# A change to a kernel

A Trainium2 kernel in raw Bass. Each change is traced through the code before it is run; then its result is given, and at the end why.

## The inputs

From the reference program:

~~~python
D_MODEL = 1024
BATCH = 1
SEQ = 256
DEPTH = 2
CHUNK = 64
N_MIXERS = 2
MLSTM_HEADS = 4
MLSTM_DK = 128
MLSTM_DV = 256
CONV_W = 4
POOL_WINDOWS = (2, 4, 8, 16)
POOL_GROUPS = 4
POOL_GW = D_MODEL // POOL_GROUPS
MEM_LEN = 256
XATTN_HEADS = 4
XATTN_HD = D_MODEL // XATTN_HEADS
D_FF = 4 * D_MODEL
N_A = (DEPTH + 1) // 2
N_B = DEPTH // 2
ALPHA = (2 * DEPTH) ** 0.25
BETA = (8 * DEPTH) ** -0.25
LN_EPS = 1e-5
DEPTH_2 = 1
N_DIFF_HEADS = 4
DIFF_HEAD_DIM = 64
DIFF_WIDTH = N_DIFF_HEADS * 2 * DIFF_HEAD_DIM
N_MLA_HEADS = 4
MLA_NOPE_DIM = 128
MLA_ROPE_DIM = 64
MLA_QK_DIM = MLA_NOPE_DIM + MLA_ROPE_DIM
MLA_V_DIM = 128
MLA_Q_RANK = 384
MLA_KV_RANK = 256
MLA_WIDTH = N_MLA_HEADS * MLA_V_DIM
MIX_WIDTH = DIFF_WIDTH + MLA_WIDTH
IN_WIDTH = 3 * DIFF_WIDTH + MLA_Q_RANK + MLA_KV_RANK + MLA_ROPE_DIM
IN_SPLITS = [DIFF_WIDTH, 2 * DIFF_WIDTH, 3 * DIFF_WIDTH,
             3 * DIFF_WIDTH + MLA_Q_RANK, 3 * DIFF_WIDTH + MLA_Q_RANK + MLA_KV_RANK]
N_MOD = 6
EPS = 1e-6
def setup_inputs(seed=0):
    out = dict(first_inputs(seed))
    for name, value in second_inputs(seed + 1).items():
        if name != "x":
            out[name + "_2"] = value
    return out
def setup_inputs(seed=0):
    import zlib
    import numpy as np
    out = dict(_drawn_inputs(seed))
    spreads = {}
    factors = {'mlstm_norm_g': 8.0,
     'pool_scale': 8.0,
     'mlp_b1': 6.071,
     'mlp_b2': 3.276,
     'lambda_q1_2': 3.104,
     'g_q_lat_2': 4.933}
    for name, (base, spread) in spreads.items():
        noise = np.random.default_rng([zlib.crc32(name.encode()), seed]).standard_normal(out[name].shape)
        drawn = base * np.exp(spread * noise) if base else spread * noise
        out[name] = __import__('jax').numpy.asarray(drawn.astype(out[name].dtype))
    for name, factor in factors.items():
        out[name] = (out[name] * factor).astype(out[name].dtype)
    return out
~~~

## The kernel

This version passes the check below. Parts that the changes do not touch are left out, as marked.

~~~python
import math
from contextlib import ExitStack
import numpy as np
import concourse.bass as bass
from concourse import mybir
F32 = mybir.dt.float32
F32R = mybir.dt.float32r
ACT = mybir.ActivationFunctionType
ALU = mybir.AluOpType
AX = mybir.AxisListType.X
ALPHA = 4 ** 0.25
LN_EPS = 1e-5
# ... lines 13 to 15 left out
NS = 4
# ... lines 17 to 24 left out
    def add(self, key):
        self.n += 1
        assert self.at.setdefault(key, self.n) == self.n, key
        return self.sem
# ... lines 29 to 34 left out
    def add(self):
        self.n += 1
        return self.sem
# ... lines 38 to 40 left out
    def then_inc(self, sem, by=1):
        return self
    def __getattr__(self, name):
        return lambda *a, **k: self
def chunk_list(I):
# ... lines 46 to 48 left out
    def add(name, src, a, b):
        out.append((name, src, a, b))
# ... lines 51 to 54 left out
    for j in range(4):
        for kh in range(2):
            add(("vo", j, kh), rows(w_in, 4 * kh, 4, 1024 + 512 * j, 1536 + 512 * j), 4, 512)
    for j in range(4):
        add(("mk", j), rows(w_kv, 0, 8, 256 * j, 256 * j + 256), 8, 256)
    for j in range(2):
        for kh in range(2):
            add(("mv", j, kh), rows(w_kv, 4 * kh, 4, 1024 + 512 * j, 1536 + 512 * j), 4, 512)
# ... lines 63 to 103 left out
    for kh, name in enumerate(("gate", "up")):
# ... lines 105 to 123 left out
def build_program(nc, I, out):
    ctx = ExitStack()
    with ctx:
        def sb(name, shape, dt=F32):
            return ctx.enter_context(nc.sbuf_tensor(name, shape, dt))
        def sem(name):
            return ctx.enter_context(nc.semaphore(name))
        counts = []
        def count(name):
            counts.append(Count(sem(name)))
            return counts[-1]
        RAW = [sb(f"raw{i}", [128, CH]) for i in range(NR)]
# ... lines 136 to 141 stand in the diff
        XH, XL = XS[:, :, 0:256], XS[:, :, 256:512]
        with nc.sbuf_tensor("KHL", [128, 4096], F32R) as KHL:
            pass
        KV = sb("KV", [128, 4096])
        FHT = sb("FHT", [128, 1280], F32R)
        FLT = sb("FLT", [128, 1280], F32R)
        with nc.sbuf_tensor("LAT", [128, 8800], F32R) as LAT:
            pass
        AR = sb("AR", [128, 8800])
        FH = [FHT[:, 512 * i:512 * i + 512] for i in range(2)]
        FL = [FLT[:, 512 * i:512 * i + 512] for i in range(2)]
        BV = [sb(f"bv{i}", [128, 1024]) for i in range(2)] + [AR[:, 1024:2048], AR[:, 6144:7168]]
# ... lines 154 to 157 left out
        YB = [ctx.enter_context(nc.psum_tensor(f"YB{i}", [128, 512], F32)) for i in range(4)]
        WB = [ctx.enter_context(nc.psum_tensor(f"WB{i}", [128, 512], F32)) for i in range(4)]
# ... lines 160 to 163 left out
                sm_at[key] = (a, a + n)
                assert a + n <= 416
            a, b = sm_at[key]
            return SM[:, a:b]
        first_quarter = lambda q: RAW[0][:, 512 * q:512 * q + 512].rearrange("p (a b) -> p a b", a=2)
        halves = lambda w: w.rearrange("p (f c) -> p f c", f=2)
        GRAW = PC[:, C_WG:C_WG + 64].rearrange("p (k c) -> p k c", k=8)
# ... lines 171 to 177 stand in the diff
        G = [BV[0][0:4, 256 * n:256 * n + 256] for n in range(4)] + [BV[1][0:4, 0:256]]
        GM = BV[0][:, :].rearrange("p (h c) -> p h c", h=4)
        YH, YL = (w[:, 0:1024].rearrange("p (k c) -> p k c", k=4) for w in (FHT, FLT))
        GH = FH[0][:, :].rearrange("p (k c) -> p k c", k=8)
# ... lines 182 to 187 stand in the diff
        UC = cols("uc", 72)
        MH = cols("mh", 2)
        CACT = cols("cact", 8)
        CT = [S[:, 2 * n:2 * n + 2, :].rearrange("p k c -> p (k c)") for n in range(2)]
        KH, KL_ = (KHL[:, 2048 * n:2048 * n + 2048].rearrange("p (k c) -> p k c", k=8) for n in range(2))
        VMH, VML = (LAT[:, a:a + 2048].rearrange("p (j t c) -> p t j c", j=2, t=2) for a in (2048, 4096))
        TMP = AR[:, 6144:8800]
        QT = [None, None] + [U[:, 0, 512 * n:512 * n + 512] for n in range(2)]
        PART = [U[:, 1, 512 * n:512 * n + 512] for n in range(2)] * 2
        PB = [TMP[:, 1024 + 512 * n:1536 + 512 * n] for n in range(2)]
        PTH, PTL = LAT[:, 8192:8704], LAT[:, 6144:6656]
        WM = TMP[:, 1536:2624]
        CROW = AR[:, 0:1024]
        MS = cols("ms", 48)
        MC = cols("mc", 48)
        GB = AR[:, 6144:8192].rearrange("p (n c) -> p n c", n=2)
        Uf = U[:, :, :].rearrange("p t c -> p (t c)")
        Sf = S[:, :, :].rearrange("p k c -> p (k c)")
        DQ = AR[:, 0:1024].rearrange("p (h c) -> p h c", h=4)
        KD = AR[:, 1024:2048].rearrange("p (h c) -> p h c", h=4)
        DV = AR[:, 3072:4096].rearrange("p (t c) -> p t c", t=2)
        QL = Uf[:, 0:768].rearrange("p (t c) -> p t c", t=2)
        KL = Uf[:, 768:1408].rearrange("p (t c) -> p t c", t=2)
        PTS = [Uf[:, 1536:1920], AR[:, 5504:5888]]
        OTS = [w.rearrange("p (t c) -> p t c", t=2) for w in (AR[:, 5888:6144], BV[1][:, 384:640])]
        E2 = [[Uf[:, 768 * n + 384 * m:768 * n + 384 * m + 384] for m in range(2)] for n in range(2)]
        CS = AR[:, 8192:8704].rearrange("p (n c) -> p n c", n=2)
# ... lines 215 to 221 left out
        LQH, LQL = (w[:, 0:768].rearrange("p (k c) -> p k c", k=3) for w in (FHT, FLT))
        LKH, LKL = (w[:, 768:1280].rearrange("p (k c) -> p k c", k=2) for w in (FHT, FLT))
# ... lines 224 to 226 left out
        TR = BV[1][:, 256:384].rearrange("p (n t c) -> p n t c", n=2, t=2)
        LB = BV[1][:, 640:896].rearrange("p (n c) -> p n c", n=4)
        LAM = cols("lam", 4)
        SECOND = [AR[:, 2048 + 512 * n:2560 + 512 * n] for n in range(2)]
        JX = {"mix": [KV[:, 0:1024], KV[:, 1024:2048]]}
        JX["ffn"] = JX["out"] = [AR[:, 0:1024], AR[:, 1024:2048]]
        SG = [AR[:, 1024 * n:1024 * n + 512] for n in range(2)]
        SU = [AR[:, 1024 * n + 512:1024 * n + 1024] for n in range(2)]
        GS, US = AR[:, 2048:2560], AR[:, 2560:3072]
# ... lines 236 to 239 left out
        mms = [n for n, c in enumerate(chunks) if c[0][0] not in ("ada", "pool") and c[0] not in (("lat", 1), ("lat", 2))]
        N = {c[0]: n for n, c in enumerate(chunks)}
        M = {chunks[n][0]: m for m, n in enumerate(mms)}
        LAT_H, LAT_L = {1: LAT[:, 0:1792], 2: KHL[:, 2048:3968]}, {1: LAT[:, 2048:3840], 2: LAT[:, 4096:6016]}
# ... lines 244 to 258 left out
        act_front, act_mlstm, act_y, act_ln, act_xa, act_mlp, act_pool, act_mix, act_ffn = (
            count("act_" + n) for n in "front mlstm y ln xa mlp pool mix ffn".split())
        dve_zero, dve_front, dve_mlstm, dve_y, dve_ln, dve_xa, dve_mlp, dve_mod, dve_mix, dve_ffn = (
# ... lines 262 to 264 left out
        def tensor(e):
# ... lines 266 to 274 left out
            def fm(m, a, b, off, o, xh=XH, xl=XL, hi=None, lo=None):
                H, L = WH[m % NS], WL[m % NS]
                at = lambda k: slice(k * b + off, k * b + off + 128)
                e.wait_ge(*w_hi[m])
                for k in range(a):
                    if hi:
                        hi(k)
                    e.matmul(o, H[:, at(k)], xh[:, k, :], start=k == 0, stop=False)
                e.wait_ge(*w_lo[m])
                for k in range(a):
                    e.matmul(o, L[:, at(k)], xh[:, k, :], start=False, stop=False)
                for k in range(a):
                    if lo:
                        lo(k)
                    f = e.matmul(o, H[:, at(k)], xl[:, k, :], start=False, stop=k == a - 1)
                return f
            def wide(m, key, fs=(0, 1), joined=True):
                H, L = WH[m % NS], WL[m % NS]
                at = lambda k, f: slice(256 * k + 128 * f, 256 * k + 128 * f + 128)
                def high(f):
                    W = bank(key + (f,))
                    e.wait_ge(*w_hi[m])
                    for k in range(8):
                        e.matmul(W[:, :], H[:, at(k, f)], XS[:, k, :], start=k == 0, stop=False)
                def low(f):
                    W = bank_of[key + (f,)]
                    e.wait_ge(*w_lo[m])
                    for k in range(8):
                        p = e.matmul(W[:, 0:256], L[:, at(k, f)], XH[:, k, :], start=False, stop=k == 7)
                    return p
                for step_ in ((high, low) if joined else ()):
                    for f in fs:
                        p = step_(f)
                for f in (() if joined else fs):
                    high(f)
                    p = low(f)
                return p
            def tm(m, a, b, c0, c1, o, t, k0, start, stop, xh=XH, xl=XL, hi=None, lo=None, pick=None, amid=None,
# ... lines 313 to 315 left out
                H, L = WH[m % NS], WL[m % NS]
                e.wait_ge(*w_hi[m])
                for k in range(a):
                    if hi:
                        hi(k)
                    e.matmul(o, xh[:, k0 + k, tk], pick(H, k), start=start and k == 0, stop=False)
                def low_w():
                    if amid:
                        amid()
                    e.wait_ge(*w_lo[m])
                    for k in range(a):
                        f = e.matmul(o, xh[:, k0 + k, tk], pick(L, k), start=False,
                                     stop=stop and low_last and k == a - 1)
                    return f
                def low_x():
                    for k in range(a):
                        if lo:
                            lo(k)
                        f = e.matmul(o, xl[:, k0 + k, tk], pick(H, k), start=False,
                                     stop=stop and not low_last and k == a - 1)
                    return f
                parts_ = (low_x, low_w) if low_last else (low_w, low_x)
                parts_[0]()
                return parts_[1]()
            def rows(stage, j, names, xs, first, last, free=None, amid=None, ts=(0, 1), stops=((512, 1024),) * 2,
                     opens=False, closes=False):
                ms = [M[n] for n in names]
                for t in ts:
# ... lines 344 to 346 left out
                    for i, (nb, n) in enumerate(order):
# ... lines 348 to 350 left out
                        if amid and t == 1 and i == len(order) - 1:
                            amid()
# ... lines 353 to 368 left out
                for n, m in enumerate(ms):
# ... lines 370 to 414 left out
            def turn(key, src, ks, cnt):
                W = bank(key)
                for n, k in enumerate(ks):
# ... lines 418 to 429 left out
            def first():
                Ws = [YB[f][:, 0:256] for f in range(2)]
                for q in range(4):
                    ks = range(2 * q, 2 * q + 2)
                    e.wait_ge(*act_front["x", q])
                    e.wait_ge(*(dve_front["w", q] if q < 3 else w_hi[0]))
                    blocks(Ws, 0, WH, XH, ks, start=True)
                    gs = range(0 if q == 1 else 2 * q, 2 * q + 2)
                    if q > 0:
                        e.wait_ge(*act_front["gates"])
# ... lines 440 to 442 left out
                    if q > 0:
                        e.wait_ge(*dve_front["gates"])
                        gate(GL, XH, gs)
                    if q > 0:
                        e.wait_ge(*dve_front["x", q - 1])
                        blocks(Ws, 0, WH, XL, range(2 * q - 2, 2 * q))
                        gate(GH, XL, range(2 * q - 2, 2 * q))
                e.wait_ge(*dve_front["x", 3])
# ... lines 451 to 483 left out
            for j in range(4):
                panel("vo", j, pe_front)
                if j == 0:
                    W = bank("uv")
                    e.wait_ge(d_idn, 16)
                    e.wait_ge(*act_front["em"])
# ... lines 490 to 492 left out
            def mt_hi(k):
                if k % 2 == 0:
                    e.wait_ge(*act_mlstm["mt", k // 2])
            def mt_lo(k):
                if k % 2 == 0:
                    e.wait_ge(*dve_mlstm["mt", k // 2])
            def keys(j):
                m = M["mk", j]
                if j > 0:
                    wide(m, ("mk", j), joined=False).then_inc(pe_mlstm.add(("mk", j)))
                    ends[m] = pe_mlstm["mk", j]
                    return
                W = bank(("mk", j))
                for f in range(2):
                    p = fm(m, 8, 256, 128 * f, W[:, 256 * f:256 * f + 256],
                           hi=mt_hi if j == f == 0 else None, lo=mt_lo if j == f == 0 else None)
                p.then_inc(pe_mlstm.add(("mk", j)))
                ends[m] = pe_mlstm["mk", j]
            def head_a(h):
                W = bank(("sw", h))
                e.wait_ge(*act_front["qc", 1])
                e.matmul(W[:, 0:256], QC[:, 4 + h, 0:128], QC[:, h, :], start=True, stop=True)
# ... lines 515 to 532 stand in the diff
            keys(0)
            keys(1)
            head_c(0)
            keys(2)
            head_a(2)
            head_c(1)
            keys(3)
            head_a(3)
            head_c(2)
            def y_turn(q):
                for t in range(2):
                    e.wait_ge(*dve_y["u", 2 * q + 1, t])
                    turn(("y", t, q), lambda k: U[:, t, 128 * k:128 * k + 128], range(4 * q, 4 * q + 4), pe_turn)
# ... lines 546 to 548 left out
            panel("mv", 0, pe_mlstm)
            head_c(3)
            y_turn(0)
            panel("mv", 1, pe_mlstm)
# ... lines 553 to 557 left out
            def ln_turn(s, t, h):
# ... lines 559 to 561 left out
                else:
                    e.wait_ge(*(act_ln if on_act(s, t, h) else dve_ln)["z", s, t, h])
                    for q in (2 * h, 2 * h + 1):
                        turn(("ln", s, t, q), lambda k: U[:, t, 128 * k:128 * k + 128], (2 * q, 2 * q + 1), pe_turn)
# ... lines 566 to 580 left out
            rows("wout", 2, [("wout", 2), ("wout", 3)], [y(2), y(3)], False, True, amid=lambda: ln_turn("00", 0, 0))
            ln_turn("00", 0, 1)
            def xattn(i, s, after):
# ... lines 584 to 594 left out
                def scores(h):
                    W = bank(("xs", i, h))
                    e.wait_ge(*dve_mlstm["mk", 3])
                    e.wait_ge(*act_xa["qh", i, h])
                    H, L = halves(FH[h % 2]), halves(FL[h % 2])
                    for t in range(2):
                        o, tk = W[:, 256 * t:256 * t + 256], slice(128 * t, 128 * t + 128)
                        for f in range(2):
                            e.matmul(o, H[:, f, tk], KH[:, 2 * h + f, :], start=f == 0, stop=False)
                        for f in range(2):
                            e.matmul(o, H[:, f, tk], KL_[:, 2 * h + f, :], start=False, stop=False)
                        e.wait_ge(*dve_xa["ql", i, h])
                        for f in range(2):
                            p = e.matmul(o, L[:, f, tk], KH[:, 2 * h + f, :], start=False, stop=f == 1)
# ... lines 609 to 618 left out
                def values(h):
# ... lines 620 to 624 left out
                    e.wait_ge(*dve_mlstm["mv", 1, 1])
# ... lines 626 to 664 left out
                rows(s_, 2, [("wo", i, 2), ("wo", i, 3)], [x(2), x(3)], False, True, amid=lambda: ln_turn(after, 0, 0))
                ln_turn(after, 0, 1)
            def mlp(i, s, tail=2, amid=None):
# ... lines 668 to 686 left out
                def down(js):
                    rows(f"w2{i}", js[0], [("w2", i, n) for n in js], [x(n) for n in js], js[0] == 0, js[-1] == 15,
                         free if js[0] == 0 else None, amid if js[-1] == 15 else None)
# ... lines 690 to 734 left out
            def latent(name, t, amid=None):
                width, Y, cuts = {"kl": (320, YB[t], ((0, 0, 6), (1, 0, 2))),
# ... lines 737 to 739 left out
                for n, (c, at, a) in enumerate(cuts):
# ... lines 741 to 743 left out
                    H, L = (LAT_H[c], LAT_L[c]) if apart else (WH[m % NS], WL[m % NS])
# ... lines 745 to 906 left out
            def mixed(j, t, amid=None):
                rows("wout2", j, [("wout2", j)], [xo(j)], j == 0, False,
                     (lambda t, nb: (act_mix["dv", nb] if t == 0 else act_mix["ql", nb])) if j == 0 else None,
                     amid, ts=(t,))
# ... lines 911 to 960 left out
            rows("wout2", 4, [("wout2", 1), ("wout2", 3)], [xo(1), xo(3)], False, True, amid=lambda: ln_turn("ffn", 0, 0))
# ... lines 962 to 992 left out
        def scalar(e):
            at, steps_ = [0], Steps(act_own)
            def hi_to(m):
                while at[0] < len(mms) and at[0] <= m:
                    k = at[0]
                    at[0] += 1
                    n = mms[k]
                    name, _, a, b = chunks[n]
                    raw, w = RAW[n % NR], WH[k % NS]
                    e.wait_ge(*(w_gated[n] if name in (("down", 9), ("down", 10)) else landed(n)))
                    if k >= NS:
                        e.wait_ge(*ends.get(k - NS, (act_own, 1)))
                    if name[0] == "qup":
                        for o, s in qup_parts(w, raw):
                            f = e.copy(o, s)
                    else:
                        f = e.copy(w[:, 0:a * b], raw[:, 0:a * b])
                    f.then_inc(w_hi.add(k))
            def wait_own():
                e.wait_ge(*steps_.now())
            def projected():
# ... lines 1014 to 1016 left out
                p.then_inc(act_front.add(("qp", 0)))
            def in_part(j):
# ... lines 1019 to 1021 left out
                p.then_inc(act_front.add(("part", j)))
            for q in range(2):
                e.dma_start(first_quarter(q), I["w_in_first"][:, 2 * q:2 * q + 2, :]).then_inc(d_first[q], 16)
            for q in range(4):
                ks, cs = slice(2 * q, 2 * q + 2), slice(512 * q, 512 * q + 512)
                e.wait_ge(d_xt[q], 16)
                e.copy(XH[:, ks, :], S[:, ks, :]).then_inc(act_front.add(("x", q)))
                if q == 1:
# ... lines 1030 to 1032 left out
                    e.copy(GH[:, :, 32:36], GRAW[:, :, 4:8]).then_inc(act_front.add("gates"))
                if q == 3:
                    e.wait_ge(d_first[q], 16)
                    e.copy(WH[0][:, cs], RAW[0][:, cs]).then_inc(w_hi.add(0))
# ... lines 1037 to 1046 left out
            e.wait_ge(*dve_front["abs"])
            e.activation(G[3], G[2], ACT.Exp, scale=-1.0).then_inc(steps_.add())
            wait_own()
            e.activation(G[4], G[3], ACT.Ln, bias=1.0).then_inc(act_front.add("ln"))
            hi_to(M["vo", 0, 0])
            in_part(2)
            e.wait_ge(*dve_front["bM"])
            e.activation(GT[32:36, :], G[2], ACT.Exp, scale=-1.0).then_inc(act_front.add("em"))
            e.wait_ge(d_cols, 16)
            e.activation(CACT, PC[:, C_C:C_C + 8], ACT.Silu).then_inc(act_front.add("cact"))
            hi_to(M["vo", 0, 1])
            in_part(3)
            hi_to(M["vo", 1, 0])
            e.wait_ge(*dve_zero["v1"])
# ... lines 1061 to 1067 stand in the diff
                    e.wait_ge(d_mem, 16)
                    mem_highs(0, 1)
                for t in range(2):
# ... lines 1071 to 1077 stand in the diff
                    freed["vo", j, t] = act_front["vo", j, t]
                if j == 0 or j == 2:
                    e.wait_ge(*dve_front["conv", j // 2 * 2 + 1])
                    e.activation(QC[:, 2 * j:2 * j + 4, :], QC[:, 2 * j:2 * j + 4, :], ACT.Silu
                                 ).then_inc(act_front.add(("qc", j // 2)))
            e.wait_ge(*pe_front["vo", 3, 1])
            mem_highs(2, 3)
            def key_high(j):
                e.wait_ge(*dve_mlstm["key", j])
                e.copy(KH[:, 2 * j:2 * j + 2, :], KEYS[j % 2]).then_inc(act_mlstm.add(("mk", j)))
            def keys(j):
                hi_to(M["mk", j] + 3)
                if j > 1:
                    key_high(j - 1)
                e.wait_ge(*pe_mlstm["mk", j])
                if j == 0:
                    W = bank_of.get(("mk", j), WB[0])
                    e.copy(KH[:, 2 * j:2 * j + 2, :], halves(W[:, :])).then_inc(act_mlstm.add(("mk", j)))
                    return
                e.wait_ge(*dve_mlstm["mt", 3])
                if j == 3:
                    e.wait_ge(*dve_mlstm["key", 1])
                for f in range(2):
                    p = e.copy(KEYP[j % 2][:, f, :], bank_of.get(("mk", j, f), WB[0])[:, 256:512])
                p.then_inc(act_mlstm.add(("key", j)))
            def head_a(h):
                D = DT[h % 2]
                if h == 0:
                    e.wait_ge(*dve_front["uc"])
                e.wait_ge(*dve_mlstm["d", h])
                e.activation(D[:, 0:256], D[:, 0:256], ACT.Exp, bias=UC[:, h:h + 1])
                e.activation(D[:, 256:384], D[:, 256:384], ACT.Exp, bias=UC[:, 36 + h:37 + h]
                             ).then_inc(act_mlstm.add(("d", h)))
            def head_c(h, amid=None):
                for t in range(2):
                    Y, w = YB[(2 * h + t) % 4], cols(("hc", h, t), 4)
                    if t == 1 and amid:
                        amid()
                    e.wait_ge(*dve_mlstm["den", h, t])
                    e.activation(JK[t], Y[:, 0:256], ACT.Square, scale=w[:, 1:2], accum_out=w[:, 2:3]
                                 ).then_inc(act_mlstm.add(("sq", h, t)))
            def mem_values(j):
                if j == 1:
                    hi_to(M["mv", 1, 1] + 2)
                for t in range(2):
                    W = bank_of.get(("mv", j, t), WB[0])
# ... lines 1124 to 1140 stand in the diff
                    W = bank_of.get(("y", t, q), WB[0])
                    e.wait_ge(*pe_turn["y", t, q])
                    for n in range(4):
                        k = 4 * q + n
                        f = e.activation((XH[:, k] if q else YH[:, k])[:, 128 * t:128 * t + 128],
                                         W[:, 128 * n:128 * n + 128], ACT.Identity,
                                         scale=PC[:, C_NG + k:C_NG + k + 1])
                    f.then_inc(act_y.add(("y", t, q)))
            mem_values(0)
            head_c(3)
# ... lines 1151 to 1155 left out
            def norm(s, g, b, between, amid=None):
                for t in range(2):
                    tk = slice(128 * t, 128 * t + 128)
                    for q in range(4):
# ... lines 1160 to 1163 left out
                        for n, k in enumerate((2 * q, 2 * q + 1)):
# ... lines 1165 to 1171 left out
                        if t == q == 0 and amid:
                            amid()
# ... lines 1174 to 1190 left out
            def pair_out(names, cnt, i):
                for n, name in enumerate(names):
# ... lines 1193 to 1299 left out
            def deviations(s, t):
                e.wait_ge(*dve_ln["mean", s, t])
                e.activation(XH[:, :, 128 * t:128 * t + 128], U[:, t, :].rearrange("p (k c) -> p k c", k=8), ACT.Square,
# ... lines 1303 to 1317 left out
            def rms_half(s, t, h):
                cs = slice(512 * h, 512 * h + 512)
# ... lines 1320 to 1324 left out
            def scaled(s, t, h):
                cs = slice(512 * h, 512 * h + 512)
# ... lines 1327 to 1545 left out
            for h in range(2):
                cs = slice(512 * h, 512 * h + 512)
                e.wait_ge(*dve_ffn["g", 0, h])
                f = e.activation(U[:, 0, cs], U[:, 0, cs], ACT.Identity, scale=r[0])
# ... lines 1550 to 1557 left out
            e.activation(U[:, 1, 0:512], U[:, 1, 0:512], ACT.Identity, scale=r[1]
                         ).then_inc(act_ffn.add(("out", 1)))
            e.wait_ge(*act_ffn["out", 1])
            e.dma_start(out[0, 128:256, 0:512], U[:, 1, 0:512]).then_inc(d_out1, 16)
        def vector(e):
# ... lines 1563 to 1566 left out
            def lo_to(m):
                while at[0] < len(chunks) and at[1] <= m:
                    n = at[0]
                    at[0] += 1
                    name, _, a, b = chunks[n]
                    raw = RAW[n % NR]
                    if name[0] == "ada":
                        e.wait_ge(*landed(n))
                        e.wait_ge(d_crow, 32)
                        for i in range(2):
                            w, c = raw[:, 1024 * i:1024 * i + 1024], 2 * name[1] + i
                            f = e.scalar_tensor_tensor(w, w, 1.0, CROW, ALU.mult, ALU.mult, accum_out=MS[:, c:c + 1])
                        f.then_inc(w_ada.add(n))
                        continue
                    if name in (("pool",), ("lat", 1), ("lat", 2)):
                        continue
                    m_ = at[1]
                    at[1] += 1
                    H, L = WH[m_ % NS], WL[m_ % NS]
                    e.wait_ge(*w_hi[m_])
                    if name[0] == "qup":
                        for (h, s), (l, _) in zip(qup_parts(H, raw), qup_parts(L, raw)):
                            f = e.tensor_tensor(l, s, h.bitcast(F32), ALU.subtract)
                    else:
                        f = e.tensor_tensor(L[:, 0:a * b], raw[:, 0:a * b], H[:, 0:a * b].bitcast(F32), ALU.subtract)
                    f.then_inc(w_lo.add(m_))
            def lo_part(m, c0, c1=None):
                n = mms[m]
                cs = slice(c0, c1 or chunks[n][2] * chunks[n][3])
                e.wait_ge(*w_hi[m])
                f = e.tensor_tensor(WL[m % NS][:, cs], RAW[n % NR][:, cs], WH[m % NS][:, cs].bitcast(F32), ALU.subtract)
# ... lines 1598 to 1604 left out
            e.memset(QP[:, :, 0:3], 0.0).then_inc(dve_zero.add("qp"))
            e.memset(V1[:, :, :, 256:258], 1.0).then_inc(dve_zero.add("v1"))
            e.memset(GT[0:64, :], 0.0).then_inc(dve_zero.add("gt"))
            for q in range(4):
                ks, cs = slice(2 * q, 2 * q + 2), slice(512 * q, 512 * q + 512)
                if q < 3:
                    e.wait_ge(d_first[q], 16)
                    e.tensor_copy(WH[0][:, cs], RAW[0][:, cs]).then_inc(dve_front.add(("w", q)))
                    e.wait_ge(*dve_front["w", q])
                else:
                    e.wait_ge(*w_hi[0])
                e.tensor_tensor(WL[0][:, cs], RAW[0][:, cs], WH[0][:, cs].bitcast(F32), ALU.subtract
                                ).then_inc(w_lo0.add(q) if q < 3 else w_lo.add(0))
                e.wait_ge(*act_front["x", q])
                if q == 1:
                    e.wait_ge(*act_front["gates"])
                    for o, c in ((0, 0), (32, 4)):
                        p = e.tensor_tensor(GL[:, :, o:o + 4], GRAW[:, :, c:c + 4], GH[:, :, o:o + 4].bitcast(F32),
                                            ALU.subtract)
                    p.then_inc(dve_front.add("gates"))
                if q == 3:
                    e.wait_ge(*pe_front["zeros"])
                e.tensor_tensor(XL[:, ks, :], S[:, ks, :], XH[:, ks, :].bitcast(F32), ALU.subtract
                                ).then_inc(dve_front.add(("x", q)))
            at[:] = [1, 1]
            def in_sum(j):
                e.wait_ge(*act_front["part", j])
# ... lines 1632 to 1634 left out
                p.then_inc(dve_front.add(("qp", j)))
                for f in range(2):
                    freed["in", j, f] = dve_front["qp", j]
            def conv(j):
                e.wait_ge(*(dve_front if j else act_front)["qp", j])
                e.wait_ge(*dve_zero["qp"])
                e.wait_ge(d_cols, 16)
                for f in range(2):
# ... lines 1643 to 1650 left out
                    p.then_inc(dve_front.add(("conv", j) if f else ("conv0", j)))
# ... lines 1652 to 1658 left out
            e.scalar_tensor_tensor(G[2], G[1], -1.0, G[1], ALU.mult, ALU.max).then_inc(dve_front.add("abs"))
            in_sum(1)
            lo_to(M["in", 3])
            e.wait_ge(*act_front["ln"])
            e.scalar_tensor_tensor(G[2], G[1], 0.0, G[4], ALU.min, ALU.subtract)
# ... lines 1664 to 1666 left out
            step(e.tensor_tensor(GT[0:4, :], G[0], G[1], ALU.subtract))
            e.tensor_tensor_scan(G[4], GT[0:4, :], GT[0:4, :], 0.0, ALU.max, ALU.max
                                 ).then_inc(dve_front.add("gm"))
            e.wait_ge(*dve_front["gm"])
            e.tensor_tensor(G[2], G[1], G[4], ALU.add).then_inc(dve_front.add("bM"))
            lo_to(M["vo", 0, 0])
            in_sum(2)
            conv(0)
            lo_to(M["vo", 0, 1])
            in_sum(3)
            conv(1)
            lo_to(M["vo", 1, 0])
            def mem_lows(*qs):
                for q in qs:
                    e.wait_ge(*act_mlstm["mt", q])
# ... lines 1682 to 1688 stand in the diff
                if j == 0:
                    W = bank_of.get("uv", WB[0])
                    e.wait_ge(*pe_front["uv"])
                    e.tensor_copy(UC.rearrange("p (t c) -> p t c", t=2),
                                  W[:, 0:128].rearrange("p (t c) -> p t c", t=2)[:, :, 0:36]
                                  ).then_inc(dve_front.add("uc"))
                    freed["uv"] = dve_front["uc"]
                if j < 2:
                    conv(2 + j)
            def decays(h):
                D = DT[h % 2]
                if h == 0:
                    e.wait_ge(d_gm, 32)
                    e.wait_ge(d_tab, 16)
                    e.wait_ge(*act_front["qc", 1])
                if h > 1:
                    e.wait_ge(*dve_mlstm["sc", h - 2])
                e.scalar_tensor_tensor(D[:, 0:256], GM[:, h, :], -1.0, MSK[:, :], ALU.mult, ALU.add)
                e.scalar_tensor_tensor(D[:, 256:384], GM[:, h, 128:256], -1.0, MSK[:, 0:128], ALU.mult, ALU.add
                                       ).then_inc(dve_mlstm.add(("d", h)))
            def weighted(h):
                D = DT[h % 2]
                W = bank_of.get(("sw", h), WB[0])
                e.wait_ge(*act_mlstm["d", h])
                e.wait_ge(*pe_mlstm["sw", h])
                if h > 1:
                    e.wait_ge(*pe_mlstm["c", h - 2, 1])
# ... lines 1716 to 1722 stand in the diff
                    e.wait_ge(*pe_mlstm["c", h, t])
# ... lines 1724 to 1729 stand in the diff
                    e.wait_ge(*po_mlstm["r", h, t])
                    if h == t == 0:
                        e.wait_ge(*act_front["vo", 3, 1])
                    e.scalar_tensor_tensor(U[:, t, 256 * h:256 * h + 256], Y(t)[:, 0:256], w[t][:, 3:4],
                                           OG[:, t, 256 * h:256 * h + 256], ALU.mult, ALU.mult
                                           ).then_inc(dve_y.add(("u", h, t)))
            def join(key, o, part, ready, cnt, done, bias=None):
# ... lines 1737 to 1749 left out
            def key_sum(j):
                e.wait_ge(*act_mlstm["key", j])
                if j == 3:
                    e.wait_ge(*dve_mlstm["mk", 1])
                for f in range(2):
                    W = bank_of.get(("mk", j, f), WB[0])
                    p = e.tensor_tensor(KEYS[j % 2][:, f, :], W[:, 0:256], KEYP[j % 2][:, f, :], ALU.add)
                p.then_inc(dve_mlstm.add(("key", j)))
                for f in range(2):
                    freed["mk", j, f] = dve_mlstm["key", j]
            def key_low(j):
                W = bank_of.get(("mk", j), WB[0])
                e.wait_ge(*act_mlstm["mk", j])
                if j > 0:
                    e.tensor_tensor(KL_[:, 2 * j:2 * j + 2, :], KEYS[j % 2], KH[:, 2 * j:2 * j + 2, :].bitcast(F32),
                                    ALU.subtract).then_inc(dve_mlstm.add(("mk", j)))
                    return
                e.tensor_tensor(KL_[:, 2 * j:2 * j + 2, :], halves(W[:, :]),
                                KH[:, 2 * j:2 * j + 2, :].bitcast(F32), ALU.subtract
                                ).then_inc(dve_mlstm.add(("mk", j)))
                freed["mk", j] = dve_mlstm["mk", j]
            def value_low(j):
                for t in range(2):
                    W = bank_of.get(("mv", j, t), WB[0])
                    e.wait_ge(*act_mlstm["mv", j, t])
                    e.tensor_tensor(VML[:, t, j, :], W[:, :], VMH[:, t, j, :].bitcast(F32), ALU.subtract
                                    ).then_inc(dve_mlstm.add(("mv", j, t)))
                    freed["mv", j, t] = dve_mlstm["mv", j, t]
            decays(0)
            decays(1)
            mem_lows(2, 3)
# ... lines 1781 to 1786 stand in the diff
            key_sum(1)
            lo_to(M["mk", 2] + 3)
# ... lines 1789 to 1801 stand in the diff
            head_c(3)
            def y_blocks(q):
                for t in range(2):
                    tk = slice(128 * t, 128 * t + 128)
                    W = bank_of.get(("y", t, q), WB[0])
                    e.wait_ge(*act_y["y", t, q])
                    for n in range(4):
                        k = 4 * q + n
                        H, L = (XH, XL) if q else (YH, YL)
                        p = e.scalar_tensor_tensor(L[:, k, tk], W[:, 128 * n:128 * n + 128],
                                                   PC[:, C_NG + k:C_NG + k + 1], H[:, k, tk].bitcast(F32),
                                                   ALU.mult, ALU.subtract)
# ... lines 1814 to 1816 left out
            lo_to(M["mv", 1, 1] + 3)
# ... lines 1818 to 1822 left out
            def evac(s, t, q, g, b):
# ... lines 1824 to 1826 left out
                for n, k in enumerate((2 * q, 2 * q + 1)):
# ... lines 1828 to 1832 left out
            def rms_low(s, t, q):
                tk = slice(128 * t, 128 * t + 128)
                e.wait_ge(*(dve_ln if on_dve(t, q) else act_ln)["hi", s, t, q])
                e.tensor_tensor(XL[:, 2 * q:2 * q + 2, tk], S[:, 2 * q:2 * q + 2, tk],
                                XH[:, 2 * q:2 * q + 2, tk].bitcast(F32), ALU.subtract
                                ).then_inc(dve_ln.add(("lo", s, t, q)))
            class Norm:
# ... lines 1840 to 1846 left out
                def total(self, t, h):
                    s, cs = self.s, slice(512 * h, 512 * h + 512)
                    e.wait_ge(*self.x_in(t, h))
                    e.wait_ge(*pe_rows[self.rows, t, h])
                    e.scalar_tensor_tensor(U[:, t, cs], X[:, t, cs], ALPHA, YB[2 * t + h][:, :], ALU.mult, ALU.add
                                           ).then_inc(dve_ln.add(("u", s, t, h)))
                def summed(self, t):
                    s = self.s
                    for h in range(2):
                        cs = slice(512 * h, 512 * h + 512)
                        e.wait_ge(*self.x_in(t, h))
                        e.wait_ge(*pe_rows[self.rows, t, h])
                        e.scalar_tensor_tensor(U[:, t, cs], X[:, t, cs], ALPHA, YB[2 * t + h][:, :], ALU.mult, ALU.add,
# ... lines 1860 to 1864 left out
                def moments(self, t, h):
                    s, cs = self.s, slice(512 * h, 512 * h + 512)
                    e.wait_ge(*dve_ln["u", s, t, h])
                    e.bn_stats(BN[:, t, 6 * h:6 * h + 6], U[:, t, cs]).then_inc(steps_.add())
# ... lines 1869 to 1873 left out
                def centred(self, t):
                    return X if (self.s, t) in (("02", 1), ("10", 0)) else U
                def centre(self, t, h):
                    s, cs = self.s, slice(512 * h, 512 * h + 512)
# ... lines 1878 to 1881 left out
                    e.scalar_tensor_tensor(O[:, t, cs], U[:, t, cs], BN[:, t, 12:13], BV[self.g][:, cs],
                                           ALU.subtract, ALU.mult).then_inc(dve_ln.add(("c", s, t, h)))
                def scale(self, t, h):
                    s, cs = self.s, slice(512 * h, 512 * h + 512)
# ... lines 1886 to 1890 left out
                    e.scalar_tensor_tensor(X[:, t, cs], self.centred(t)[:, t, cs], BN[:, t, 14:15], BV[self.b][:, cs],
                                           ALU.mult, ALU.add).then_inc(dve_ln.add(("x", s, t, h)))
                def low(self, t, h):
                    s = self.s
                    W, at_ = bank_of.get(("ln", s, t, h), WB[0]), (slice(None), slice(4 * h, 4 * h + 4),
                                                                  slice(128 * t, 128 * t + 128))
                    e.wait_ge(*act_ln["hi", s, t, h])
                    e.tensor_tensor(XL[at_], W[:, :].rearrange("p (k c) -> p k c", k=4), XH[at_].bitcast(F32),
                                    ALU.subtract).then_inc(dve_ln.add(("lo", s, t, h)))
# ... lines 1900 to 1905 left out
                def second(self):
# ... lines 1907 to 1909 left out
                    self.low(0, 0)
                    self.scale(1, 0)
                    self.low(0, 1)
                    self.centre(1, 1)
                    self.scale(1, 1)
                    self.low(1, 0)
                    self.low(1, 1)
# ... lines 1917 to 1924 left out
            def xattn(i):
                def q(h):
                    lo_to(M["wq", i, h] + 3)
                def scores(h, amid=None):
# ... lines 1929 to 1932 left out
                    if amid:
                        amid()
# ... lines 1935 to 1940 left out
                def values(h):
                    W = bank_of.get(("xv", i, h), WB[0])
                    e.wait_ge(*act_xa["o", i, h])
                    e.tensor_tensor(XL[:, 2 * h:2 * h + 2, :], halves(W[:, :]),
                                    XH[:, 2 * h:2 * h + 2, :].bitcast(F32), ALU.subtract
                                    ).then_inc(dve_xa.add(("o", i, h)))
                    freed["xv", i, h] = dve_xa["o", i, h]
                def turned_low(h):
# ... lines 1949 to 1952 left out
                    e.tensor_tensor(PTL, W[:, :], PTH.bitcast(F32), ALU.subtract).then_inc(dve_xa.add(("pt", i, h)))
# ... lines 1954 to 1956 left out
                def query_low(h):
                    e.wait_ge(*act_xa["qh", i, h])
                    e.tensor_tensor(FL[h % 2], QT[h] if h > 1 else YB[2 + h][:, :], FH[h % 2].bitcast(F32),
                                    ALU.subtract).then_inc(dve_xa.add(("ql", i, h)))
# ... lines 1961 to 1984 left out
            def mlp(i, R0, late=None, tail=2):
                def low(j):
# ... lines 1987 to 2002 left out
                for j in range(16):
# ... lines 2004 to 2014 left out
                    if 4 <= j < 8:
                        n, b_in = bv_of.get(("b2", i), (0, (d_bv[0], 16)))
                        t, h = divmod(j - 4, 2)
                        cs = slice(512 * h, 512 * h + 512)
# ... lines 2019 to 2055 left out
            def rms_z(s, t, h):
                cs = slice(512 * h, 512 * h + 512)
# ... lines 2058 to 2060 left out
            def rms_square(s, t, h, x):
                cs = slice(512 * h, 512 * h + 512)
# ... lines 2063 to 2072 left out
            def third_low(c0, c1):
                cs = slice(c0, c1)
# ... lines 2075 to 2130 left out
            def rotary():
                cs, sn = TR[:, 0], TR[:, 1]
# ... lines 2133 to 2216 left out
            def merged(b):
                e.wait_ge(*act_mix["xd", b])
                e.tensor_tensor(XL[:, 2 * b:2 * b + 2, :], DQ[:, 2 * b:2 * b + 2, :],
                                XH[:, 2 * b:2 * b + 2, :].bitcast(F32), ALU.subtract).then_inc(dve_mix.add(("xd", b)))
# ... lines 2221 to 2299 left out
            def gated(rows, cnt, n, t, h):
                cs = slice(512 * h, 512 * h + 512)
# ... lines 2302 to 2304 left out
                e.tensor_tensor(X[:, t, cs], X[:, t, cs], U[:, t, cs], ALU.add).then_inc(cnt.add(("gated", t, h)))
# ... lines 2306 to 2341 left out
            def low_h(j, src):
                e.wait_ge(*act_ffn["h", j])
                e.tensor_tensor(FL[j % 2], src, FH[j % 2].bitcast(F32), ALU.subtract).then_inc(dve_ffn.add(("h", j)))
# ... lines 2345 to 2381 left out
            def by_g(t, h):
                cs = slice(512 * h, 512 * h + 512)
                e.wait_ge(*dve_ffn["gated", t, h])
                e.tensor_tensor(U[:, t, cs], X[:, t, cs], BV[gi][:, cs], ALU.mult).then_inc(dve_ffn.add(("g", t, h)))
# ... lines 2386 to 2406 left out
        def gpsimd(e):
# ... lines 2408 to 2422 left out
            e.wait_ge(*act_front["x", 3])
            e.wait_ge(*dve_front["x", 3])
            e.dma_start(MSK[:, :], I["c_msk"]).then_inc(d_tab, 16)
            e.wait_ge(*dve_front["gm"])
            e.dma_start(gm_rows, G[4]).then_inc(d_gm, 16)
            e.wait_ge(d_gm, 16)
            e.wait_ge(*act_front["em"])
            e.dma_start(GM, gm_rows.partition_broadcast(128)).then_inc(d_gm, 16)
            e.wait_ge(*act_front["vo", 0, 1])
            e.dma_start(S[:, :, :], I["mem_t"]).then_inc(d_mem, 16)
            e.wait_ge(*po_front["mh"])
            for h in range(4):
                for t in range(2):
                    w = cols(("hc", h, t), 4)
                    e.wait_ge(*act_mlstm["sq", h, t])
# ... lines 2438 to 2467 left out
            e.wait_ge(*act_front["cact"])
# ... lines 2469 to 2535 left out
        def sync(e):
# ... lines 2537 to 2580 left out
            e.dma_start(out[0, 0:128, :], U[:, 0, :]).then_inc(d_out0, 16)
            e.wait_ge(*dve_ffn["out"])
            e.dma_start(out[0, 128:256, 512:1024], U[:, 1, 512:1024]).then_inc(d_out0, 16)
# ... lines 2584 to 2656 left out
~~~

## The check

Each version is built for the chip and then run in the instruction-level simulator with its race detector on. The run must end, and the outputs must be finite and agree with the reference within bounds. A version can fail by a data race, a semaphore race, a deadlock, NaN or inf, wrong values, a read of memory that it has not written, or a refusal by the build. The simulator fills memory that was never written with NaN and refuses most reads of bytes that still belong to an earlier tile. The race detector takes semaphore waits and drains, with what follows from them, as order. Queue order serves between TensorE's matmuls and transposes, except in the row-tile case below; on another engine it does not order a compute instruction's write after an earlier compute instruction's read, whatever the distance. It also counts as data races, when nothing orders them, two engines on one PSUM bank and 32-partition quadrant, reads included; two matmuls from different row tiles of one tiling mode into one bank and quadrant; and two Pool instructions in which different Q7 cores both read or both write the same 16 partitions, the cores being counted from each operand's start partition. A wait on an engine's compute instruction covers its earlier compute instructions. Most reads of SBUF or PSUM bytes last written under another tensor's name are refused, padding included.

## Change 1, to the kernel above

~~~diff
--- before.py
+++ after.py
@@ -136,6 +136,8 @@
         WH = [sb(f"wh{i}", [128, CH], F32R) for i in range(NS)]
         WL = [sb(f"wl{i}", [128, CH], F32R) for i in range(NS)]
         X = sb("X", [128, 2, 1024])
+        with nc.sbuf_tensor("UR", [128, 2048], F32R) as UR:
+            pass
         U = sb("U", [128, 2, 1024])
         S = sb("S", [128, 8, 256])
         XS = sb("XS", [128, 8, 512], F32R)
@@ -171,7 +173,9 @@
         gb = PC[:, C_GB:C_GB + 2]
         QP = AR[:, 0:8 * 260].rearrange("p (k c) -> p k c", k=8)
         QC = AR[:, 2080:2080 + 2048].rearrange("p (k c) -> p k c", k=8)
-        V1 = AR[:, 4128:4128 + 2064].rearrange("p (h t c) -> p t h c", t=2, h=4)
+        V1, VH = (w.rearrange("p (h t c) -> p t h c", t=2, h=4)
+                  for w in (LAT[:, 4128:6192].bitcast(F32), LAT[:, 4128:6192]))
+        VL = UR[:, :].rearrange("p (t c) -> p t c", t=2)
         OG = AR[:, 6192:6192 + 2048].rearrange("p (t c) -> p t c", t=2)
         GT = AR[:, 8240:8240 + 256]
         MSK = AR[:, 8544:8800]
@@ -182,6 +186,7 @@
         GL = FL[0][:, :].rearrange("p (k c) -> p k c", k=8)
         DT = [AR[:, 384 * n:384 * n + 384] for n in range(2)]
         SC = [AR[:, 768 + 384 * n:1152 + 384 * n] for n in range(2)]
+        SCH, SCL = ([w[:, 384 * n:384 * n + 384] for n in range(2)] for w in (FHT, FLT))
         JK = [AR[:, 1536:1792], AR[:, 1792:2048]]
         KEYP, KEYS = ([S[:, 4 * a + 2 * n:4 * a + 2 * n + 2, :] for n in range(2)] for a in range(2))
         INP = [None, U[:, 0, 0:512], U[:, 0, 512:1024], U[:, 1, 0:512]]
@@ -515,18 +520,22 @@
                 e.matmul(W[:, 256:384], QC[:, 4 + h, 128:256], QC[:, h, 128:256], start=True, stop=True
                          ).then_inc(pe_mlstm.add(("sw", h)))
             def head_c(h):
-                C = SC[h % 2]
-                e.wait_ge(*dve_mlstm["sc", h])
-                e.wait_ge(*act_front["vo", 1, 1])
+                H, L = SCH[h % 2], SCL[h % 2]
+                e.wait_ge(*act_mlstm["sc", h])
+                e.wait_ge(*act_front["vh", 1])
                 for t in range(2):
                     Y = YB[(2 * h + t) % 4]
                     if h > 1:
                         e.wait_ge(*dve_y["u", h - 2, t])
-                    if t == 0:
-                        p = e.matmul(Y[:, 0:258], C[:, 0:128], V1[:, 0, h, :], start=True, stop=True)
-                    else:
-                        e.matmul(Y[:, 0:258], C[:, 128:256], V1[:, 0, h, :], start=True, stop=False)
-                        p = e.matmul(Y[:, 0:258], C[:, 256:384], V1[:, 1, h, :], start=False, stop=True)
+                    parts_ = [(slice(0, 128), 0)] if t == 0 else [(slice(128, 256), 0), (slice(256, 384), 1)]
+                    for n, (cs, s) in enumerate(parts_):
+                        e.matmul(Y[:, 0:258], H[:, cs], VH[:, s, h, :], start=n == 0, stop=False)
+                    e.wait_ge(*dve_front["vl", 1])
+                    for cs, s in parts_:
+                        e.matmul(Y[:, 0:256], H[:, cs], VL[:, s, 256 * h:256 * h + 256], start=False, stop=False)
+                    e.wait_ge(*dve_mlstm["low", h])
+                    for cs, s in parts_:
+                        p = e.matmul(Y[:, 0:258], L[:, cs], VH[:, s, h, :], start=False, stop=s == t)
                     p.then_inc(pe_mlstm.add(("c", h, t)))
             head_a(0)
             head_a(1)
@@ -1061,7 +1070,17 @@
             def mem_highs(*qs):
                 for q in qs:
                     e.copy(XH[:, 2 * q:2 * q + 2, :], S[:, 2 * q:2 * q + 2, :]).then_inc(act_mlstm.add(("mt", q)))
+            def value_high(j):
+                for t in range(2):
+                    e.wait_ge(*act_front["vo", j, t])
+                    p = e.copy(VH[:, t, 2 * j:2 * j + 2, 0:256],
+                               U[:, t, 512 * j:512 * j + 512].rearrange("p (h c) -> p h c", h=2))
+                p.then_inc(act_front.add(("vh", j)))
+            e.wait_ge(*dve_front["qp", 3])
             for j in range(4):
+                if j == 1 or j == 2:
+                    hi_to(M["vo", j, 0] + 3)
+                    value_high(j - 1)
                 hi_to(M["vo", j, 1] + 3)
                 if j == 3:
                     e.wait_ge(*pe_front["vo", 3, "half"])
@@ -1071,7 +1090,7 @@
                     W = bank_of.get(("vo", j, t), WB[0])
                     e.wait_ge(*pe_front["vo", j, t])
                     if j < 2:
-                        f = e.copy(V1[:, t, 2 * j:2 * j + 2, 0:256], W[:, :].rearrange("p (h c) -> p h c", h=2))
+                        f = e.copy(U[:, t, 512 * j:512 * j + 512], W[:, :])
                     else:
                         f = e.activation(OG[:, t, 512 * j - 1024:512 * j - 512], W[:, :], ACT.Sigmoid)
                     f.then_inc(act_front.add(("vo", j, t)))
@@ -1124,17 +1143,25 @@
                     e.wait_ge(*pe_mlstm["mv", j, t])
                     e.copy(VMH[:, t, j, :], W[:, :]).then_inc(act_mlstm.add(("mv", j, t)))
                 hi_to(M["mv", j, 1] + 3)
+            def weighted_high(h):
+                e.wait_ge(*dve_mlstm["sc", h])
+                e.copy(SCH[h % 2], SC[h % 2]).then_inc(act_mlstm.add(("sc", h)))
             head_a(0)
             head_a(1)
+            hi_to(M["mk", 0] + 3)
+            weighted_high(0)
+            weighted_high(1)
             keys(0)
             keys(1)
             head_c(0)
             keys(2)
             head_a(2)
+            weighted_high(2)
             head_c(1)
             keys(3)
             head_a(3)
             key_high(3)
+            weighted_high(3)
             head_c(2, lambda: hi_to(M["mv", 0, 1] + 2))
             def y_blocks(q):
                 for t in range(2):
@@ -1682,7 +1709,18 @@
                     e.tensor_tensor(XL[:, 2 * q:2 * q + 2, :], S[:, 2 * q:2 * q + 2, :],
                                     XH[:, 2 * q:2 * q + 2, :].bitcast(F32), ALU.subtract
                                     ).then_inc(dve_mlstm.add(("mt", q)))
+            def value_rest(j):
+                e.wait_ge(*act_front["vh", j])
+                for t in range(2):
+                    at_ = slice(512 * j, 512 * j + 512)
+                    p = e.tensor_tensor(VL[:, t, at_].rearrange("p (h c) -> p h c", h=2),
+                                        U[:, t, at_].rearrange("p (h c) -> p h c", h=2),
+                                        V1[:, t, 2 * j:2 * j + 2, 0:256], ALU.subtract)
+                p.then_inc(dve_front.add(("vl", j)))
             for j in range(4):
+                if j == 3:
+                    value_rest(0)
+                    value_rest(1)
                 lo_to(M["vo", j, 1] + 3)
                 if j == 3:
                     mem_lows(0, 1)
@@ -1716,7 +1754,11 @@
                 e.scalar_tensor_tensor(SC[h % 2], W[:, 0:384], 128 ** -0.5, D, ALU.mult, ALU.mult
                                        ).then_inc(dve_mlstm.add(("sc", h)))
                 freed["sw", h] = dve_mlstm["sc", h]
-            def head_c(h, amid=None):
+            def weighted_low(h):
+                e.wait_ge(*act_mlstm["sc", h])
+                e.tensor_tensor(SCL[h % 2], SC[h % 2], SCH[h % 2].bitcast(F32), ALU.subtract
+                                ).then_inc(dve_mlstm.add(("low", h)))
+            def head_c(h, amid=None, ahead=None):
                 Y, w = (lambda t: YB[(2 * h + t) % 4]), [cols(("hc", h, t), 4) for t in range(2)]
                 for t in range(2):
                     em = UC[:, 36 * t + 32 + h:36 * t + 33 + h]
@@ -1724,6 +1766,8 @@
                     step(e.tensor_scalar(w[t][:, 0:1], Y(t)[:, 256:257], -1.0, em, ALU.mult, ALU.max))
                     step(e.tensor_scalar(w[t][:, 0:1], Y(t)[:, 256:257], w[t][:, 0:1], None, ALU.max))
                     e.reciprocal(w[t][:, 1:2], w[t][:, 0:1]).then_inc(dve_mlstm.add(("den", h, t)))
+                if ahead:
+                    ahead()
                 for t in range(2):
                     if t == 1 and amid:
                         amid()
@@ -1781,6 +1825,8 @@
             weighted(0)
             weighted(1)
             lo_to(M["mk", 0] + 3)
+            weighted_low(0)
+            weighted_low(1)
             lo_to(M["mk", 1] + 3)
             key_low(0)
             head_c(0)
@@ -1789,13 +1835,13 @@
             decays(2)
             key_sum(2)
             weighted(2)
-            head_c(1, lambda: key_low(1))
+            head_c(1, lambda: key_low(1), lambda: weighted_low(2))
             lo_to(M["mk", 3] + 3)
             key_sum(3)
             decays(3)
             key_low(2)
             weighted(3)
-            head_c(2, lambda: lo_to(M["mv", 0, 1] + 2))
+            head_c(2, lambda: lo_to(M["mv", 0, 1] + 2), lambda: weighted_low(3))
             key_low(3)
             value_low(0)
             lo_to(M["mv", 0, 1] + 3)
~~~

### Trace

**1. The hunks in order.**
- Names `UR`, [128, 2048] F32R, opened and closed just before `U` (8192 bytes per partition each).
- `V1` moves from `AR` to `LAT[:, 4128:6192]` through an F32 bitcast. `VH` is the F32R view of the same bytes and `VL` is `UR`.
- `SCH`, `SCL`: columns 0:768 of `FHT` and `FLT`.
- PE `head_c`: three F32R products replace one F32 product. It waits on `act_mlstm["sc"]`, `act_front["vh", 1]`, `dve_front["vl", 1]` and `dve_mlstm["low"]`.
- Scalar: a wait on `qp 3`, `value_high`, value copies into `U`, and `weighted_high` in four places.
- Vector: `value_rest`, `weighted_low`, and an `ahead` hook.

**2. Does `UR` lie on `U`?** `UR` is released at `pass`, and the next allocation is `U`, of equal size. `KHL` over `KV` and `LAT` over `AR` are built with the same construct. Net growth is zero. `VL[:, t, c]` is column 1024t+c, and so is `U[:, t, c]`.

**3. First use of the `U` bytes.** `INP` puts partial sums in `U[:, 0, 0:512]`, `U[:, 0, 512:1024]` and `U[:, 1, 0:512]`, which Vector's `in_sum(j)` reads. Could a value copy land on an unread partial sum? `e.wait_ge(*dve_front["qp", 3])` stands before the loop. `in_sum(3)` is the last of them, and a wait covers that engine's earlier instructions. Can the wait starve? `in_sum(3)` needs `part 3` and, before it, `w_hi` of vo(0,1); Scalar issues both earlier. No starvation.

**4. Who writes each byte of `VH`, and under which name?** Columns 256:258 of each block come from `e.memset(V1[:, :, :, 256:258], 1.0)`, now under `LAT`. Columns 0:256 come from `value_high`, also under `LAT`. The matmul reads all 258 under `LAT`. 1.0 loses nothing to rounding. The memset writes F32 bits that an F32R operand reads; the Trainium skill does not state a rule on the producer's dtype there, so a small doubt about the build remains.

**5. Value split by hand.** j=0, t=0: Scalar writes `U[:, 0, 0:512]` and increments `vo 0 0`. At loop trip 1, `value_high(0)` waits on that increment and writes heads 0 and 1 of `VH`. j=1 follows at trip 2, into heads 2 and 3. `value_rest(j)` waits on `vh j`, reads `U` under the name `U`, subtracts the rounded view, and writes `UR` over the very bytes of its first input. Could the in-place write hurt? The Vector page warns about shifted overlap in 2-port modes; this is `tensor_tensor` in fp32, which has no 2-port mode, and the shift is zero. The Scalar read of those bytes precedes through `vh`. In order.

**6. Does the split weight loop stall?** Chunk order is vo 00, 01, 10, 11, 20, 21, 30, 31, mk 0 to 3. With NS=4, entry k needs the end of k−4.
- Trip 1: `hi_to` to vo21 needs vo01; then `value_high(0)`; then vo30 needs vo10.
- Trip 2: vo31 needs vo11; `value_high(1)`; then mk0 needs vo20.
- Vector at j=2 already waits for `w_hi` of mk0, which Scalar issues after `value_high(1)`. So `value_rest(0)` and `value_rest(1)` at j=3 wait on increments that need nothing from Vector after that point.

The old single call has only been cut in two.

**7. Old contents of `FHT` and `FLT`.** GH and GL live in columns 0:512, read by PE in `first()`. `weighted_high(0)` waits on `sc 0`, made by `weighted(0)` after `pe_mlstm["sw", 0]`, which PE issues later than `first()`. Vector's reads of GH precede `sc 0` on its own queue. `weighted_low(0)` writes `FLT` after the same `sw`. The gate buffers are dead by then.

**8. Reuse between heads.** h=2 reuses `SC[0]`, `SCH[0]` and `SCL[0]`. `weighted(2)` waits on `pe_mlstm["c", 0, 1]`. PE's c(0) had waited on `act_mlstm["sc", 0]` and `dve_mlstm["low", 0]`, so the Scalar read of `SC[0]` and the Vector reads of `SC[0]` and `SCH[0]` are complete. `weighted_high(2)` follows through `sc 2`, and `weighted_low(2)` through `act sc 2`. h=3 repeats this with c(1,1). Each removed direct PE read of `SC` is replaced by this chain.

**9. PE arithmetic.** t=0: one part, H·VH with start, H·VL on 0:256, L·VH with `stop=s == t`, that is 0==0. t=1: parts s=0 and s=1; start only at n=0, stop only at s=1 in the last loop. Columns 256:258 receive H·1 and L·1, so the denominator is complete. One bank holds 258 fp32 columns. Only the L·VL term is missing, the same omission as in `fm`.

**10. Overwriting `VL` with `U`.** Vector writes `U[:, 0, 256h:256h+256]`, yet c(h,1) also reads `VL[:, 0, ...]`. Is t=1 finished? The first loop of Vector's `head_c` waits on `c h t` for both t before the second loop writes anything. Head 1's bytes stay under `UR` while head 0's become `U`, and `y_turn` reads only rewritten columns.

**11. `VML` over `VH`.** `value_low(0)` writes `LAT` 4096:5120: head 0 (4128:4644) and most of head 1 (4644:5160). It comes after Vector's `head_c(2)`, hence after c(0) and c(1). `value_low(1)` writes 5120:6144, reaching head 3. Its call is among the left-out lines, but those are untouched, and `V1` held these same columns before. Vector's own read of `V1` is ordered by vl, then PE's c, then Vector's wait.

**12. Deadlock over heads.**
- Start: Scalar runs head_a(0), head_a(1), `hi_to` mk3, then waits on sc 0 and sc 1. Vector makes those from d, sw and earlier work, and only afterwards needs `w_hi` mk3, already issued.
- Middle: Scalar runs keys(2), head_a(2), weighted_high(2), head_c(1). Vector runs decays(2), key_sum(2), weighted(2), then den 1. `weighted_low(2)` finds `act sc 2` issued before Scalar's head_c(1), and Pool's r 1 needs only den 1 and sq 1.
- Last: `weighted_high(3)` needs sc 3, which needs d 3 from head_a(3), earlier on Scalar, and sw 3, which PE issues before head_c(2). PE head_c(2) needs u 0 and low 2, both issued. `weighted_low(3)` precedes head_c(3)'s wait.

No cycle appears.

**13. End of `SCH` and `SCL`.** `YH` takes `FHT` 0:1024 after `pe_turn["y", t, 0]`, issued behind PE head_c(3); matmuls complete in program order. Vector's read of `SCH[1]` for h=3 preceded `low 3`, which c(3) awaited. `YL` follows through `act_y`.

**14. Weighing.** No fault was found on any printed line. The riskiest new access is the in-place `VL` over `U`, closed by the `vh` wait and by the two `c h t` waits ahead of the `u` writes. What remains is the F32 memset under an F32R operand and the unseen lines. The forecast is a pass.

Verdict before the run: it passes the check (chance of passing: 85 in 100).

### Result

The version passed the check. It also gave the right result on a Trainium2 chip.

## Why change 1 passed

A near version read memory that it had not written, or went out of bounds:

~~~text
RuntimeError: Attempt to read data for sbuf tensor AR (id: 28) accessed memory that's potentially conflicting with
  - LAT (line 150, 
~~~

From that version to this one:

~~~diff
--- before.py
+++ after.py
@@ -174,5 +174,6 @@
         QP = AR[:, 0:8 * 260].rearrange("p (k c) -> p k c", k=8)
         QC = AR[:, 2080:2080 + 2048].rearrange("p (k c) -> p k c", k=8)
-        V1, VH = (w[:, 4128:4128 + 2064].rearrange("p (h t c) -> p t h c", t=2, h=4) for w in (AR, LAT))
+        V1, VH = (w.rearrange("p (h t c) -> p t h c", t=2, h=4)
+                  for w in (LAT[:, 4128:6192].bitcast(F32), LAT[:, 4128:6192]))
         VL = UR[:, :].rearrange("p (t c) -> p t c", t=2)
         OG = AR[:, 6192:6192 + 2048].rearrange("p (t c) -> p t c", t=2)
~~~

The change can most easily break on the name of the value bytes. `value_high` writes the rounded values to `VH`, and `value_rest` then subtracts `V1[:, t, 2 * j:2 * j + 2, 0:256]`, meant to be those same bytes seen as F32. Memory layout alone does not make that legal: the check's rule refuses most reads of bytes last written under another tensor's name.

`for w in (LAT[:, 4128:6192].bitcast(F32), LAT[:, 4128:6192])` keeps it right, since memset, copy, subtraction and matmul all then go under `LAT`. The 2064 columns are 4 heads × 2 × 258.

The near version took `V1` from `AR` and `VH` from `LAT`. Its message refuses a read of `AR` conflicting with `LAT`; it does not print the instruction, but the two versions differ only in the tensor of `V1`, and the one printed read of `V1` is in `value_rest`, after `value_high` had written `LAT`. By the same rule the matmul's columns 256:258, set by the memset under `AR` and read as `VH`, would also be refused (not run).

The order holds too: `e.wait_ge(*act_front["vh", j])` puts the copy before the subtraction, and the two `c h t` waits put the matmuls' reads of `VL` before `U` is written over it.

The trace in hindsight. Step 4 decided it: it asked under which name `VH` is written, and placed both the memset and the copy under `LAT`. Step 5 covered the likely refused read, `value_rest`'s, only as "subtracts the rounded view" without checking its name, and step 14 ranked the `VL` over `U` reuse as riskier than this name.

Step 11 rested on left-out lines for where `value_low(1)` is called, and so did step 12 for "Pool's r 1 needs only den 1 and sq 1", where only the `sq` wait is printed.

The pass settles step 4's doubt about an F32 memset under an F32R operand: this build accepts it. The chip run is a separate result and was right.

To carry over. When a buffer is given a second view of another dtype, check that every read of those bytes goes through the tensor name that last wrote them, the memset of its padding or ones columns included; here a bitcast rather than an overlaid tensor does it.
